# A change to a kernel

A Trainium2 kernel in raw Bass. Each change is traced through the code before it is run; then its result is given, and at the end why.

## The inputs

From the reference program:

~~~python
D_MODEL = 1024
BATCH = 1
SEQ = 512
DEPTH = 1
CHUNK = 64
HEAD_DIM = 64
N_HEADS_FOX = 8
N_HEADS_CHUNK = 8
WIDTH_FOX = N_HEADS_FOX * HEAD_DIM
WIDTH_CHUNK = N_HEADS_CHUNK * HEAD_DIM
LEFT_CHUNKS = 8
BAND_CHUNKS = LEFT_CHUNKS + 1
REL_CLIP = 128
Q_BLOCK = 128
D_FF = 2816
CONV_WIDTH = 3
LN_EPS = 1e-5
N_MOD = 6
PROJ_SIZES = (WIDTH_FOX, WIDTH_FOX, WIDTH_FOX, N_HEADS_FOX,
              WIDTH_CHUNK, WIDTH_CHUNK, WIDTH_CHUNK, D_MODEL, D_MODEL)
PROJ_COLS = sum(PROJ_SIZES)
N_META = 16
EPS = 1e-6
ATT_HEADS = 8
ATT_KV_HEADS = 2
ATT_HEAD_DIM = 64
WINDOW = 128
WINDOW_CHUNKS = WINDOW // CHUNK
GLA_HEADS = 4
GLA_DK = 64
GLA_DV = 128
GLA_GATE_RANK = 16
GLA_GATE_TEMP = 16.0
ATT_Q = ATT_HEADS * ATT_HEAD_DIM
ATT_KV = ATT_KV_HEADS * ATT_HEAD_DIM
GLA_QK = GLA_HEADS * GLA_DK
GLA_V = GLA_HEADS * GLA_DV
SPLITS = (ATT_Q, ATT_KV, ATT_KV, GLA_QK, GLA_QK, GLA_V, GLA_V, GLA_GATE_RANK, D_MODEL, D_MODEL)
_drawn_inputs = setup_inputs
def setup_inputs(seed=0):
    out = dict(first_inputs(seed))
    for name, value in second_inputs(seed + 1).items():
        if name != "x":
            out[name + "_2"] = value
    return out
def setup_inputs(seed=0):
    import zlib
    import numpy as np
    out = dict(_drawn_inputs(seed))
    spreads = {}
    factors = {'rel_bias': 4.532,
     'conv_b': 8.0,
     'b_ada': 5.327,
     'ln1_b': 4.207,
     'ln2_b': 4.463,
     'ffn1_norm_2': 5.965,
     'mix_norm_2': 4.459,
     'gla_gate_b_2': 4.647,
     'gla_out_norm_2': 23.419,
     'att_sinks_2': 64.0,
     'ffn2_norm_2': 21.76}
    for name, (base, spread) in spreads.items():
        noise = np.random.default_rng([zlib.crc32(name.encode()), seed]).standard_normal(out[name].shape)
        drawn = base * np.exp(spread * noise) if base else spread * noise
        out[name] = __import__('jax').numpy.asarray(drawn.astype(out[name].dtype))
    for name, factor in factors.items():
        out[name] = (out[name] * factor).astype(out[name].dtype)
    return out
~~~

## The kernel

This version passes the check below. Parts that the changes do not touch are left out, as marked.

~~~python
from contextlib import ExitStack
import concourse.bass as bass
from concourse import mybir
FP32 = mybir.dt.float32
F32R = mybir.dt.float32r
BF16 = mybir.dt.bfloat16
ACT = mybir.ActivationFunctionType
ALU = mybir.AluOpType
AX = mybir.AxisListType
P = 128
D = 1024
KT = D // P
SEQ = 512
META = 16
TOK = SEQ + META
# ... lines 16 to 18 left out
HEADS = 8
# ... lines 20 to 24 left out
GLA_CHUNKS = SEQ // CHUNK
RANK = 16
ADA = 6 * KT
# ... lines 28 to 33 stand in the diff
ALPHA = 2.0 ** 0.25
LN_EPS = 1e-5
RMS_EPS = 1e-6
NEG = -1e30
WC = KT * 2 * P
# ... lines 39 to 42 left out
VECS = [("b_ada", ADA), ("conv_w", 3 * 2 * FT), ("conv_b", 2 * FT), ("ln1_g", KT), ("ln1_b", KT),
        ("ln2_g", KT), ("ln2_b", KT), ("ffn1_norm", KT), ("mix_norm", KT), ("ffn2_norm", KT),
        ("final_norm", KT), ("gla_gate_b", 2), ("gla_out_norm", 1), ("sinks", HEADS), ("b_f", 1)]
VEC_AT = {name: sum(w for _, w in VECS[:i]) for i, (name, _) in enumerate(VECS)}
VEC_COLS = sum(w for _, w in VECS)
# ... lines 48 to 52 left out
FRONT = [("Q", 0, 2), ("K", 0, 4), ("V", 0, 0), ("Q", 1, 3), ("K", 1, 5), ("V", 1, 1),
# ... lines 54 to 85 left out
def slot_of(n, woven=WOVEN):
    done = 0
# ... lines 88 to 119 left out
def build_program(nc, wts, wfg, wlow, wdown, wada, cond, vecs, xT, metaT, gate_w, band_rel, cf, cb, cw, cs, out):
    st, words = plan()
    n_chunks = len(words)
    with ExitStack() as ctx:
# ... lines 124 to 126 left out
        def sem(name):
            if name not in sems:
                sems[name] = ctx.enter_context(nc.semaphore(name))
            return sems[name]
        W_raw = sb("W_raw", [P, 2, WC], FP32)
        W_hi = sb("W_hi", [P, 2, WC], F32R)
        with ExitStack() as over:
            W_first = sb("W_first", [P, 2, WC], FP32, over)
# ... lines 135 to 139 left out
        X = sb("X", [P, KT, TOK], FP32)
        H_hi = sb("H_hi", [P, KT, TOK], F32R)
        with ExitStack() as over:
            SQ = sb("SQ", [P, KT, TOK], FP32, over)
        H_lo = sb("H_lo", [P, KT, TOK], F32R)
        T = sb("T", [P, 3 * 2 * TOK], FP32)
        V = sb("V", [P, VEC_COLS], FP32)
        CF = sb("CF", [P, 3 * P], FP32)
        mod = sb("mod", [P, ADA], FP32)
        mod1 = sb("mod1", [P, ADA], FP32)
        inv_d = sb("inv_d", [P, P], FP32)
        eps_ln = sb("eps_ln", [P, 1], FP32)
# ... lines 152 to 157 left out
        BAND = T[:, 0:2 * D].rearrange("p (h c) -> p h c", h=HEADS)
# ... lines 159 to 164 left out
        with ExitStack() as over:
            N1 = sb("N1", [P, KT, TOK], FP32, over)
            N2 = sb("N2", [P, KT, TOK], FP32, over)
            DEV = sb("DEV", [P, TOK], FP32, over)
            INV = sb("INV", [P, TOK], FP32, over)
# ... lines 170 to 172 left out
        with ExitStack() as over:
# ... lines 174 to 186 left out
            F2 = sb("F2", [P, SEQ], F32R, over)
            silu_c = sb("silu_c", [P, D], FP32, over)
            PICK = sb("PICK", [P, HEADS], F32R, over)
            BAND0 = sb("BAND0", [P, HEADS], FP32, over)
# ... lines 191 to 208 left out
        with ExitStack() as over:
            O2G_hi = sb("O2G_hi", [P, 4, SEQ], F32R, over)
            O2G_lo = sb("O2G_lo", [P, 4, SEQ], F32R, over)
            GB = sb("GB", [P, KT, SEQ], FP32, over)
            KL = sb("KL", [P, NB + 1, 2 * P], FP32, over)
            S = sb("S", [P, 2, GLA_CHUNKS, P], FP32, over)
# ... lines 215 to 218 left out
            GR = sb("GR", [P, GLA_HEADS, SEQ], FP32, over)
# ... lines 220 to 244 left out
        def vec(name, k=0, n=1):
            return V[:, bass.ds(k + VEC_AT[name], n)]
# ... lines 247 to 294 left out
        C_SQUARE, C_SPREAD, C_DEV1, C_INV1, C_SHIFT, C_VAR2, C_DEV2, C_INV2, C_MEAN, C_CROSS, C_VAR1, C_POWER = range(12)
# ... lines 296 to 302 left out
        SC_IN = INV[:, 0:12 * NB].rearrange("p (c b) -> p c b", b=NB)
        def first_step(k, what):
            return 4 * (k // 2) + 2 * (what == "hi") + k % 2 + 1
# ... lines 306 to 309 left out
            def sem(self, what):
                return sem(f"{self.family}_{what}")
# ... lines 312 to 328 left out
            def reach(self, what, value):
                return self.sem(what), value + sum(m.count(what) for m in norms[:self.number] if m.family == self.family)
# ... lines 331 to 351 left out
        norms = [
            Norm(0, META, SEQ, True, modv1("sc1"), modv("sh1"), "H", None),
            Norm(1, META, SEQ, True, vv("ln1_g"), vv("ln1_b"), "X", "out1"),
            Norm(2, META, SEQ, True, modv1("sc2"), modv("sh2"), "H", 1),
            Norm(3, META, SEQ, True, vv("ln2_g"), vv("ln2_b"), "X", "down1"),
# ... lines 357 to 359 left out
            Norm(7, META, SEQ, False, vv("final_norm"), None, "N", "down3"),
        ]
# ... lines 362 to 368 stand in the diff
                eng.wait_ge(sem("residual"), RESIDUAL[n.src_ready] + k + 1)
        def kv_at(m, n):
# ... lines 371 to 381 left out
        def og_of(m):
            return (TC, LL)[m][:, :, 0:SEQ]
# ... lines 384 to 391 stand in the diff
            after = words[s.c + 2 * n]
            def round_of(i, step, size):
# ... lines 394 to 398 left out
            with eng.Fori(0, n - 1) as i:
                round_of(i, 2, s.words[0])
            round_of(n - 1, 2, after)
        def walk(eng, split, s, n, per, body, after_first=None, ahead=False):
# ... lines 403 to 430 left out
        def _(sp):
            def load(src, c):
                if not (c.step == 0 and c.base < 2):
                    sp.wait_ge(w_lo, (c + -1).n)
                n = src.shape[-1]
                sp.dma_start(W_raw[:, c.odd, 0:n], src).then_inc(w_loaded[c.odd], 16)
            def pick(arr, n):
                return arr[bass.ds(n, 1)].rearrange("o p n -> (o p) n")
            def load_stage(name):
# ... lines 440 to 452 left out
                if name in ("merge1", "merge2"):
                    first = 13 if name == "merge1" else 82
                    for m in range(4):
                        for k in range(2):
                            load(pick(wts, first + 3 * m + k), At(s.c + 2 * m + k))
                    return
                arr = wdown if s.words[0] == WD else wts
                plain = [w for w in s.words if w == s.words[0]]
                with sp.Fori(0, len(plain) // 2) as i:
                    for k in range(2):
                        load(pick(arr, 2 * i + (s.at + k)), At(s.c + k, 2, i))
            def load_ada(g):
# ... lines 465 to 477 stand in the diff
            for name, _, _ in STAGES[1:]:
                load_stage(name)
            for k in range(KT):
                sp.wait_ge(*RMS_OUT.reach("done", k + 1))
                sp.dma_start(out[:, k, :], N2[:, k, 0:SEQ]).then_inc(sem("stored"), 16)
            sp.wait_ge(sem("stored"), 16 * KT)
        @block.gpsimd
# ... lines 485 to 502 stand in the diff
                    hi = H_hi[:, k, n.at:n.at + n.tok].bitcast(FP32)
                    pool.wait_ge(sem("pair_whole"), k + 1)
                    nc.gpsimd.tensor_tensor(H_lo[:, k, n.at:n.at + n.tok], source(k), hi, ALU.subtract).then_inc(n.sem("done"), 1)
# ... lines 506 to 508 left out
            small_load(RESET[:, :], cs, "mix_const_loaded")
            small_load(CW[:, :], cw, "mix_const_loaded")
            small_load(GW[:, :], gate_w, "mix_const_loaded")
            pool.wait_ge(sem("mix_const_loaded"), 48)
        @block.tensor
        def _(pe):
# ... lines 515 to 577 left out
            def statistic(n, bank, tile_of, ready, done):
# ... lines 579 to 582 left out
                last.then_inc(done, 1)
# ... lines 584 to 651 left out
            def front_project(s, k, ready=None):
# ... lines 653 to 666 left out
                else:
                    for m in range(2):
                        for kt in range(KT):
# ... lines 670 to 673 left out
                            xh, xl = H_hi[:, kt, META:TOK], H_lo[:, kt, META:TOK]
# ... lines 675 to 679 left out
            def first_projections():
                def tile(k, kt):
                    for m in range(2):
# ... lines 683 to 691 stand in the diff
                        if kt == KT - 1:
                            last.then_inc(w_used, 1)
                    if kt == 1:
                        last.then_inc(sem("first_quarter"), 1)
            def win_scores(t):
                pair = [(score_bank(u), *win_unit(u)) for u in (t, t + 1)]
                i = pair[0][5]
                w, at, q = win_width(i), KEYS_AT[i], slice(i * P, (i + 1) * P)
# ... lines 700 to 782 left out
            def column_norm(n, after):
# ... lines 784 to 790 left out
                column_sums(n, "two", ST[0:HEAD, :], SC)
            def column_sums(n, where, rows, cols):
                for k in range(KT):
                    pe.wait_ge(*n.reach("squared", k + 1))
                    r = 32 * (k % 2)
# ... lines 796 to 801 stand in the diff
                    last = nc.tensor.transpose(PS[:, 5, blk * HEAD:(blk + 1) * HEAD], rows[:, blk * P:(blk + 1) * P], ident[0:HEAD, 0:HEAD])
                last.then_inc(sem("norm_turned"), 1)
                keep_clock(bank, waits[1])
                pe.wait_ge(sem("norm_column"), COLUMNS[where] + 3)
                spread(cols).then_inc(sem("norm_spread"), 1)
                keep_clock(bank, waits[2])
            def first_norm():
                n = LN_IN
                for j in range(KT // 2):
# ... lines 811 to 817 stand in the diff
                    last = mm(PS[:, 7, blk * P:(blk + 1) * P], cols[:, C_INV1, blk:blk + 1].to_broadcast([P, P]), ident,
                              start=True, stop=True)
# ... lines 820 to 1086 left out
            pe.wait_ge(sem("consts"), 1)
            first_norm()
            first_projections()
            s = st["forget"]
# ... lines 1091 to 1096 stand in the diff
            s = st["first"]
# ... lines 1098 to 1104 stand in the diff
                    next(dense, None)
            for _ in dense:
                pass
# ... lines 1108 to 1132 left out
        def _(act):
            def activate(*a, **kw):
                return nc.scalar.activation(*a, **kw)
            def split(c, size, free=False):
# ... lines 1137 to 1139 left out
                activate(W_hi[:, c.odd, 0:size], W_raw[:, c.odd, 0:size], ACT.Copy).then_inc(w_hi, 1)
            def used(c):
                act.wait_ge(w_used, (c + 1).n)
# ... lines 1143 to 1149 stand in the diff
                    wait_src(act, n, k)
                    activate(N1[:, k, 0:n.tok], n.src(k), ACT.Square).then_inc(n.sem("squared"), 1)
            def square_of(k):
# ... lines 1153 to 1159 left out
            def late_root(n):
                act.wait_ge(*n.reach("variance", 1))
                activate(halves(RS[:, 0:n.tok], n.tok), n.spread(n.late_bank), ACT.Sqrt, bias=eps_rms[:, :]
                         ).then_inc(n.sem("deviation"), 1)
            def norm(n, between=lambda: None, before_root=lambda: None, after_tile=lambda k: None):
                if n.center:
                    for k in range(KT):
                        act.wait_ge(*n.reach("centred", k + 1))
                        activate(SQ[:, k, 0:n.tok], n.centred(k), ACT.Square).then_inc(n.sem("squared"), 1)
                else:
# ... lines 1170 to 1176 stand in the diff
                activate(halves(DEV[:, 0:n.tok], n.tok), n.spread(6), ACT.Sqrt, bias=(eps_ln if n.center else eps_rms)[:, :]
                         ).then_inc(n.sem("deviation"), 1)
# ... lines 1179 to 1181 left out
                for k in range(KT):
                    act.wait_ge(*n.reach("scaled", k + 1))
                    dst = H_hi[:, k, n.at:n.at + n.tok] if n.to == "H" else n.src(k)
# ... lines 1185 to 1188 left out
                    ins.then_inc(n.sem("rounded" if n.to == "H" else "done"), 1)
# ... lines 1190 to 1192 left out
            def front_steps():
                for t in range(UNITS + 5):
# ... lines 1195 to 1203 left out
                    if t < UNITS:
# ... lines 1205 to 1208 left out
                        activate(PR[:, t % 3, 0:w], score_bank(t)[:, 0:w], ACT.Exp, bias=fstat[:, 0, t:t + 1],
                                 accum_out=fstat[:, 1, t:t + 1]).then_inc(sem("f_prob"), 1)
                    v = t - 4
                    if v >= 0 and v % (2 * NB) == 2 * NB - 1:
# ... lines 1213 to 1219 stand in the diff
                what, g, _ = FRONT[k]
                used(At(chunk_of(k)))
                src = PS[:, front_bank(k, 0):front_bank(k, 0) + 2, :]
                if what == "G":
                    retire(activate(GA[:, 2 * g:2 * g + 2, :], src, ACT.Copy), s, At(k))
                elif what == "V":
                    activate(VF[g].rearrange("p b h e -> p (b h) e"), src.rearrange("p m (b e) -> p (m b) e", e=HEAD), ACT.Copy
# ... lines 1227 to 1230 left out
            def front_dense(s):
                for k in range(LEAD, len(FRONT)):
# ... lines 1233 to 1236 left out
                    if k == LEAD + 4:
                        activate(EXCH[:, :], exch, ACT.Copy)
                        act.wait_ge(sem("band_bias"), 1)
                        activate(BAND_hi[:, :, :], BAND, ACT.Copy).then_inc(sem("band_hi"), 1)
# ... lines 1241 to 1244 left out
            def back_query(g):
                act.wait_ge(sem("att_q_raw"), g + 1)
                activate(WQH[:, 2 * g:2 * g + 2, :], GR[:, 2 * g:2 * g + 2, :], ACT.Copy, scale=QSCALE).then_inc(sem("att_q_hi"), 1)
# ... lines 1248 to 1252 left out
            def back_values():
# ... lines 1254 to 1256 left out
                activate(both[0:META, SEQ:SEQ + P], PS[0:META, TURNED, 0:P], ACT.Copy).then_inc(sem("att_v_hi"), 1)
# ... lines 1258 to 1291 left out
            def win_steps():
                for t in range(WIN_UNITS + 5):
# ... lines 1294 to 1305 left out
                    if t < WIN_UNITS:
# ... lines 1307 to 1311 left out
                        activate(PRW[:, t % 3, 0:w], score_bank(t)[:, 0:w], ACT.Exp, bias=stat[:, 0, t:t + 1],
                                 accum_out=stat[:, 1, t:t + 1]).then_inc(sem("att_prob"), 1)
                        activate(stat[:, 4, t:t + 1], vec("sinks", h), ACT.Exp, bias=stat[:, 0, t:t + 1]).then_inc(sem("att_sink"), 1)
                    v = t - 4
                    if v >= 0 and v % (2 * NB) == 2 * NB - 1:
                        pair = v // (2 * NB)
                        act.wait_ge(sem("att_pv"), 2 * pair + 2)
                        activate(O2A_hi[:, pair, :], PS[:, PVOUT, :], ACT.Copy).then_inc(sem("att_ohi"), 1)
# ... lines 1320 to 1331 left out
            def gla_steps():
                for t in range(GLA_STEPS):
# ... lines 1334 to 1339 left out
                    for m, at in ((0, 10), (1, 17)):
# ... lines 1341 to 1353 left out
                        if t == at + 8:
                            act.wait_ge(sem("og_gated"), m + 1)
                            activate(O2G_hi[:, 2 * m:2 * m + 2, :], og_of(m), ACT.Copy).then_inc(sem("o2_hi"), 1)
# ... lines 1357 to 1381 left out
            def merge_one(name, gate, m_hi):
                s = st[name]
                def body(i, step, k):
# ... lines 1385 to 1398 left out
                    else:
                        act.wait_ge(sem("merged_sum"), rnd + (MERGED[name] + 1))
                        activate(m_hi[:, bass.ds(2 * rnd, 2), :], TC[:, :, 0:SEQ], ACT.Copy).then_inc(sem("merged_hi"), 1)
                walk(act, split, s, 2, 4, body)
            def up_first(name):
# ... lines 1404 to 1417 left out
                def hidden(i):
                    act.wait_ge(sem("hidden_prod"), i + 2)
                    activate(G_hi[:, bass.ds(i * 2, 2), 0:SEQ], TC[:, :, 0:SEQ], ACT.Copy).then_inc(sem("hidden_hi"), 1)
                walk_ahead(act, split, s, FH, body, hidden)
            def up_second(name, tok, n, squares_left):
# ... lines 1423 to 1427 left out
                def body(i, step, k):
# ... lines 1429 to 1431 left out
                    else:
                        act.wait_ge(sem("hidden_prod"), i + (HIDDEN[name] + 2))
                        activate(G_hi[:, bass.ds(i * 2, 2), 0:tok], TC[:, :, 0:tok], ACT.Copy).then_inc(sem("hidden_hi"), 1)
                walk(act, split, s, FH, 2, body, root)
            def column_norm(n, after_tile):
# ... lines 1437 to 1439 left out
                act.wait_ge(sem("norm_column"), COLUMNS["two"] + 2)
                activate(SC[:, C_DEV1, :], SC[:, C_VAR1, :], ACT.Sqrt, bias=eps_ln[:, :]).then_inc(n.sem("deviation"), 1)
                for k in range(KT):
                    act.wait_ge(*n.reach("scaled", k + 1))
                    activate(n.src(k), N2[:, k, 0:SEQ], ACT.Identity, bias=n.bias(k)).then_inc(n.sem("done"), 1)
# ... lines 1445 to 1449 left out
            def first_norm():
                n = LN_IN
# ... lines 1452 to 1460 stand in the diff
                    for k in (2 * two, 2 * two + 1):
                        act.wait_ge(*n.reach("rounded", first_step(k, "tile")))
                        activate(H_hi[:, k, META:TOK], N2[:, k, 0:SEQ], ACT.Copy).then_inc(n.sem("rounded"), 1)
            def out_norm():
# ... lines 1465 to 1469 left out
                activate(SC[:, C_DEV1, :], PS[:, 0:NB, 0], ACT.Sqrt, bias=eps_rms[:, :]).then_inc(n.sem("deviation"), 1)
            def pair_norm():
                one_, two = LN_1, LN_MID
# ... lines 1473 to 1476 left out
                activate(SC[:, C_DEV1, :], SC[:, C_VAR1, :], ACT.Sqrt, bias=eps_ln[:, :]).then_inc(one_.sem("deviation"), 1)
                act.wait_ge(sem("norm_column"), COLUMNS["pair"] + 8)
                activate(SC[:, C_DEV2, :], SC[:, C_VAR2, :], ACT.Sqrt, bias=BS[:, 3:4]).then_inc(one_.sem("deviation"), 1)
                for k in range(KT):
                    act.wait_ge(*one_.reach("scaled", 2 * k + 2))
                    activate(H_hi[:, k, META:TOK], N1[:, k, 0:SEQ], ACT.Identity, bias=two.bias(k)).then_inc(two.sem("rounded"), 1)
                    activate(N1[:, k, 0:SEQ], N1[:, k, 0:SEQ], ACT.Identity, bias=two.bias(k)).then_inc(sem("pair_whole"), 1)
                    activate(one_.src(k), N2[:, k, 0:SEQ], ACT.Identity, bias=one_.bias(k))
            def scale_residual(name, n, per):
                s = st[name]
# ... lines 1487 to 1493 stand in the diff
            def only_split(name, n, per):
# ... lines 1495 to 1505 stand in the diff
            for k in range(2):
                split(At(k + 2), words[k + 2], free=True)
# ... lines 1508 to 1510 left out
            activate(W_hi[:, 0, WF:WC], W_raw[:, 0, WF:WC], ACT.Copy).then_inc(sem("v_part"), 1)
# ... lines 1512 to 1520 left out
            act.wait_ge(sem("fox_scan"), 1)
            for at in (0, HEAD):
# ... lines 1523 to 1529 stand in the diff
            pair_norm()
            up_first("up1")
# ... lines 1532 to 1557 left out
        def _(dve):
            vector = nc.vector
            def split(c, size):
                dve.wait_ge(w_hi, (c + 1).n)
                vector.tensor_tensor(W_lo[:, c.odd, 0:size], W_raw[:, c.odd, 0:size],
                                     W_hi[:, c.odd, 0:size].bitcast(FP32), ALU.subtract).then_inc(w_lo, 1)
            def used(c):
                dve.wait_ge(w_used, (c + 1).n)
            def late_tile(n, k):
                dve.wait_ge(*n.reach("rounded", k + 1))
                vector.scalar_tensor_tensor(out=H_lo[:, k, n.at:n.at + n.tok], in0=n.src(k), scalar=n.gain(k),
                                            in1=H_hi[:, k, n.at:n.at + n.tok].bitcast(FP32), op0=ALU.mult, op1=ALU.subtract
                                            ).then_inc(n.sem("done"), 1)
# ... lines 1571 to 1581 left out
            def add_square(k):
# ... lines 1583 to 1586 left out
                vector.tensor_tensor(square_tile(0), square_tile(0), square_tile(k), ALU.add).then_inc(n.sem("added"), 1)
# ... lines 1588 to 1593 left out
            def leave(n, k):
                dve.wait_ge(*n.reach("rounded", k + 1))
                hi = H_hi[:, k, n.at:n.at + n.tok].bitcast(FP32)
# ... lines 1597 to 1602 left out
                ins.then_inc(n.sem("done"), 1)
            def norm(n, between=lambda: None, before_scale=lambda: None, after_tile=lambda k: None):
                if n.center:
                    dve.wait_ge(*n.reach("mean", 1))
                    for k in range(KT):
                        vector.tensor_tensor(halves(n.centred(k), n.tok), halves(n.src(k), n.tok), n.spread(4),
                                             ALU.subtract).then_inc(n.sem("centred"), 1)
# ... lines 1610 to 1614 left out
                for k in range(KT):
                    vector.scalar_tensor_tensor(out=N2[:, k, 0:n.tok], in0=n.centred(k), scalar=n.gain(k),
                                                in1=INV[:, 0:n.tok], op0=ALU.mult, op1=ALU.mult
                                                ).then_inc(n.sem("done" if n.to == "N" else "scaled"), 1)
# ... lines 1619 to 1648 left out
            def front_rest(s, k):
# ... lines 1650 to 1658 left out
                if what == "Q":
                    ins = vector.scalar_tensor_tensor(out=QL[g][:, :, :], in0=src, scalar=QSCALE,
                                                      in1=QH[g][:, :, :].bitcast(FP32), op0=ALU.mult, op1=ALU.subtract)
                else:
                    ins = vector.tensor_tensor(KR[g][:, :, :], src, KH[g][:, :, :].bitcast(FP32), ALU.subtract)
                ins.then_inc(sem("f_out_lo"), 1)
                dve.wait_ge(sem("f_out_lo"), k + 1)
# ... lines 1666 to 1676 stand in the diff
                for k in range(LEAD, len(FRONT)):
                    start = slot_of((k - LEAD) * TILE_MMS)
                    yield start + 2
# ... lines 1680 to 1682 left out
                    if ada < ADA:
# ... lines 1684 to 1703 left out
            def scaled_pair(s, k, dst, done):
# ... lines 1705 to 1707 left out
                vector.tensor_tensor(dst[:, 2 * g:2 * g + 2, :], PS[:, bank:bank + 2, :], root_twice(), ALU.mult).then_inc(sem(done), 1)
            def freed(k, done, value):
                dve.wait_ge(sem(done), value)
# ... lines 1711 to 1746 left out
            def back_sums():
                dve.wait_ge(sem("gate_log"), 2)
                dve.wait_ge(sem("gate_min"), 2)
                vector.tensor_tensor(TA[:, :, :], TA[:, :, :], TB[:, :, :], ALU.subtract).then_inc(sem("gate_logsig"), 1)
# ... lines 1751 to 1882 left out
            def scaled_gate(s, k):
                what, g, _ = BACK[k]
                dst, done = (GR, "gr_raw") if what == "gr" else (GB, "gate_kept")
# ... lines 1886 to 1979 left out
            def out_squares():
                for k in range(1, KT - 1):
# ... lines 1982 to 1984 left out
                    vector.tensor_tensor(SQ[:, 0, 0:SEQ], SQ[:, 0, 0:SEQ], SQ[:, k, 0:SEQ], ALU.add).then_inc(sem("presummed"), 1)
            def column_rows(n, rows):
                dve.wait_ge(*n.reach("variance", 1))
                vector.tensor_copy(rows[:, :], PS[0:HEAD, 6, :]).then_inc(sem("norm_rows"), 1)
            def column_total(where, cols):
                dve.wait_ge(sem("norm_turned"), TURNS[where] + 1)
                vector.tensor_copy(cols[:, C_MEAN:C_POWER + 1, :].rearrange("p (h c) b -> p h c b", h=2), turned()
                                   ).then_inc(sem("norm_column"), 1)
                dve.wait_ge(sem("norm_column"), COLUMNS[where] + 1)
                vector.tensor_tensor(cols[:, C_VAR1, :], cols[:, C_VAR1, :], cols[:, C_MEAN, :], ALU.add).then_inc(sem("norm_column"), 1)
            def column_inverse(n, cols):
                dve.wait_ge(*n.reach("deviation", 1))
                vector.reciprocal(cols[:, C_INV1, :], cols[:, C_DEV1, :]).then_inc(sem("norm_column"), 1)
            def column_norm(n, after_tile):
                dve.wait_ge(*n.reach("mean", 1))
                for k in range(KT):
                    vector.tensor_tensor(n.centred(k), n.src(k), PS[:, 1, :], ALU.subtract).then_inc(n.sem("centred"), 1)
# ... lines 2002 to 2004 left out
                dve.wait_ge(sem("norm_spread"), SPREADS["two"] + 1)
# ... lines 2006 to 2012 left out
            def out_norm():
# ... lines 2014 to 2017 left out
                for k in range(KT):
                    vector.scalar_tensor_tensor(out=N2[:, k, 0:SEQ], in0=n.src(k), scalar=n.gain(k), in1=PS[:, 7, :],
                                                op0=ALU.mult, op1=ALU.mult).then_inc(n.sem("done"), 1)
# ... lines 2021 to 2040 left out
            def pair_residual():
# ... lines 2042 to 2044 left out
                for k in range(4):
# ... lines 2046 to 2052 left out
                    for m in range(2):
                        f = 2 * k + m
                        vector.scalar_tensor_tensor(out=n.src(f), in0=pview(At(k), m, SEQ)[:, 0, :], scalar=modv1("g1")(f),
                                                    in1=n.src(f), op0=ALU.mult, op1=ALU.add).then_inc(sem("residual"), 1)
                    dve.wait_ge(sem("residual"), 2 * k + 2)
                    dve.sem_inc(psum_free[k % 2], 1)
                    if k == 0:
                        vector.tensor_tensor(total, n.src(0), n.src(1), ALU.add).then_inc(sem("presummed"), 1)
                    elif k < 3:
                        for f in (2 * k, 2 * k + 1):
                            dve.wait_ge(sem("presummed"), PRESUMMED["out1"] + f - 1)
                            vector.tensor_tensor(total, total, n.src(f), ALU.add).then_inc(sem("presummed"), 1)
            def pair_norm():
                one_, two = LN_1, LN_MID
                dve.wait_ge(*one_.reach("mean", 1))
                for k in range(KT):
                    vector.tensor_tensor(N1[:, k, 0:SEQ], one_.src(k), PS[:, 1, :], ALU.subtract).then_inc(one_.sem("centred"), 1)
# ... lines 2070 to 2092 left out
                for k in range(KT):
# ... lines 2094 to 2100 left out
                    vector.scalar_tensor_tensor(out=N1[:, k, 0:SEQ], in0=N2[:, k, 0:SEQ], scalar=BC[:, 0, k:k + 1], in1=PS[:, 1, :],
                                                op0=ALU.add, op1=ALU.subtract).then_inc(sem("shifted"), 1)
# ... lines 2103 to 2137 left out
            def up_second(name, tok, n):
# ... lines 2139 to 2151 left out
                        dve.wait_ge(sem("hidden_prod"), i + (HIDDEN[name] + 2))
                        hidden_rest(name, i, tok)
                walk(dve, split, s, FH, 2, body, lambda: late_root(n, lambda: split(At(s.c + 2), WC)))
# ... lines 2155 to 2211 stand in the diff
                vector.tensor_scalar(mod1[:, c0:c1], mod[:, c0:c1], 1.0, None, ALU.add).then_inc(sem(done), 1)
            vector.memset(one[:, :], 1.0)
# ... lines 2214 to 2221 stand in the diff
            for k in range(2):
                split(At(k + 2), words[k + 2])
# ... lines 2224 to 2227 left out
            vector.tensor_tensor(W_lo[:, 0, WF:WC], W_raw[:, 0, WF:WC], W_hi[:, 0, WF:WC].bitcast(FP32), ALU.subtract)
# ... lines 2229 to 2237 left out
            vector.tensor_tensor(F[:, 0, :], F[:, 0, :], F[:, 1, :], ALU.subtract).then_inc(sem("gate_logsig"), 1)
            dve.wait_ge(sem("gate_logsig"), 1)
            vector.tensor_tensor_scan(F[:, 2, :], one[0:HEADS, :].to_broadcast([HEADS, SEQ]), F[:, 0, :], 0.0,
                                      ALU.mult, ALU.subtract).then_inc(sem("fox_scan"), 1)
# ... lines 2242 to 2275 left out
            for k in range(4):
                split(At(s.c + k + 1), words[s.c + k + 1])
                used(At(s.c + k))
                for t in (2 * k, 2 * k + 1):
                    x = X[:, t, META:TOK]
                    vector.tensor_tensor(x, PS[:, 4 * (k % 2) + 2 * (t % 2), :], x, ALU.add).then_inc(sem("residual"), 1)
# ... lines 2282 to 2288 left out
def kernel(**inputs):
# ... lines 2290 to 2299 left out
    def cols(v):
# ... lines 2301 to 2315 left out
    wts = []
# ... lines 2317 to 2337 left out
    reach = (kpos // CHUNK <= qpos // CHUNK) & (kpos // CHUNK >= qpos // CHUNK - 2)
# ... lines 2339 to 2373 left out
~~~

## The check

Each version is built for the chip and then run in the instruction-level simulator with its race detector on. The run must end, and the outputs must be finite and agree with the reference within bounds. A version can fail by a data race, a semaphore race, a deadlock, NaN or inf, wrong values, a read of memory that it has not written, or a refusal by the build. The simulator fills memory that was never written with NaN and refuses most reads of bytes that still belong to an earlier tile.

## Change 1, to the kernel above

~~~diff
--- before.py
+++ after.py
@@ -28,6 +28,7 @@
 ADA_FIRST = 2 * KT
 ADA_GROUPS = ((0, 2), (8, 10), (2, 4), (10, 12), (4, 6), (12, 14), (6, 8), (14, 16))
 ADA_LOW = 4
+ADA_POOL = (0, 1, 3, 5, 7)
 ADA_WOVEN = ADA_FIRST + 2
 ADA_BAND = ADA_FIRST + 8
 ADA_PAIR = 6
@@ -362,7 +363,7 @@
         LN_IN, LN_1, LN_MID, LN_2, RMS_1, RMS_MIX, RMS_2, RMS_OUT = norms
         def wait_src(eng, n, k):
             if n.src_ready is None:
-                eng.wait_ge(sem(f"x_loaded{k // 4}"), 16)
+                eng.wait_ge(sem(f"x_loaded{k // 2}"), 16)
             elif isinstance(n.src_ready, int):
                 eng.wait_ge(*norms[n.src_ready].reach("done", k + 1))
             else:
@@ -384,8 +385,6 @@
         squares = KL.rearrange("p b c -> p (b c)")[:, 0:2 * SEQ].rearrange("p (h t) -> p h t", h=2)
         def ada_ahead(t):
             return A_low[:, t, :] if t < ADA_LOW else A_high[:, t - ADA_LOW, :]
-        def first_mod(tile, s0, g):
-            return tile[:, 0:ADA_FIRST].rearrange("p (s k) -> p s k", s=2)[:, s0:2, 2 * g:2 * g + 2]
         def retire(ins, s, b):
             return ins.then_inc(psum_free[b.odd], 1)
         def walk_ahead(eng, split, s, n, body, tail):
@@ -465,13 +464,18 @@
                 t0, t1 = ADA_GROUPS[g]
                 dst = A_low[:, t0:t1, :] if t0 < ADA_LOW else A_high[:, t0 - ADA_LOW:t1 - ADA_LOW, :]
                 sp.dma_start(dst, wada[t0:t1].rearrange("s p n -> p s n")).then_inc(sem(f"ada_ahead{g}"), 16)
-            for h in range(2):
-                sp.dma_start(X[:, 4 * h:4 * h + 4, META:TOK], xT[:, 4 * h:4 * h + 4, :]).then_inc(sem(f"x_loaded{h}"), 16)
+            def load_first(half):
+                cols = slice(half * WC // 2, (half + 1) * WC // 2)
+                for k in range(2):
+                    sp.dma_start(W_first[:, k, cols], pick(wts, FRONT[k][2])[:, cols]).then_inc(sem(f"first_loaded{half}"), 16)
+            for j in range(KT // 2):
+                sp.dma_start(X[:, 2 * j:2 * j + 2, META:TOK], xT[:, 2 * j:2 * j + 2, :]).then_inc(sem(f"x_loaded{j}"), 16)
             sp.dma_start(silu_c[:, :], cond).then_inc(sem("cond_loaded"), 16)
-            for g in range(4):
-                load_ada(g)
+            for half in range(2):
+                for g in (2 * half, 2 * half + 1):
+                    load_ada(g)
+                load_first(half)
             for k in range(2):
-                sp.dma_start(W_first[:, k, :], pick(wts, FRONT[k][2])).then_inc(sem(f"first_loaded{k}"), 16)
                 sp.sem_inc(w_loaded[k], 16)
             for g in range(4, 8):
                 load_ada(g)
@@ -485,18 +489,43 @@
         def _(pool):
             def small_load(dst, src, name):
                 pool.dma_start(dst, src).then_inc(sem(name), 16)
-            small_load(V[:, :], vecs, "vec_loaded")
+            def first_low(k):
+                n = LN_IN
+                pool.wait_ge(*n.reach("rounded", first_step(k, "hi")))
+                nc.gpsimd.tensor_tensor(H_lo[:, k, META:TOK], N2[:, k, 0:SEQ], H_hi[:, k, META:TOK].bitcast(FP32), ALU.subtract
+                                        ).then_inc(n.sem("done"), 1)
+            def first_shifts(g):
+                for t in ADA_POOL:
+                    if t // 2 == g:
+                        pool.wait_ge(sem(f"ada_ahead{2 * g}"), 16)
+                        nc.gpsimd.tensor_tensor(ada_ahead(t), ada_ahead(t), silu_c[:, :], ALU.mult).then_inc(sem("ada_product"), 1)
+                if g:
+                    first_low(2 * g - 2)
+                    pool.wait_ge(sem("ada_used"), 3 * g)
+                pool.wait_ge(sem("ada_summed"), g + 2)
+                shift = mod[:, 2 * g:2 * g + 2]
+                nc.gpsimd.tensor_tensor(shift, shift, vec("b_ada", 2 * g, 2), ALU.add).then_inc(sem("mod_shift"), 1)
+                if g:
+                    first_low(2 * g - 1)
+            pool.wait_ge(sem("x_loaded3"), 16)
+            small_load(V[:, :], vecs, "const_loaded")
             small_load(CF[:, :], cf, "const_loaded")
             small_load(CB[:, :], cb, "const_loaded")
+            pool.wait_ge(sem("silu_c"), 1)
+            pool.wait_ge(sem("const_loaded"), 48)
+            for g in range(KT // 2):
+                first_shifts(g)
+            for k in (KT - 2, KT - 1):
+                first_low(k)
             rows = bass.AP(tensor=band_rel.tensor, offset=0, ap=[[1, P], [3 * P, HEADS], [1, 2 * P]])
             for t in range(ADA_FIRST, ADA):
-                pool.wait_ge(sem("ada_used"), max(t - 1, ADA_FIRST))
+                pool.wait_ge(sem("ada_used"), max(t - 1, ADA_FIRST) - len(ADA_POOL))
                 small_load(A_ring[t % 2][:, :], wada[t], f"ada_loaded{t % 2}")
                 if t == ADA_BAND:
                     small_load(BAND, rows, "band_loaded")
             pool.wait_ge(sem("f_pv"), 2 * HEADS)
             small_load(X[:, :, META:TOK], xT, "x_again")
-            small_load(X[:, :, 0:META], metaT, "meta_loaded")
+            small_load(X[:, :, 0:META], metaT, "x_again")
             def low_parts(n, source):
                 for k in range(KT):
                     pool.wait_ge(*n.reach("rounded", k + 1))
@@ -683,9 +712,9 @@
                         a = kt * 2 * P + m * P
                         last = mm(PS[:, front_bank(k, m), :], W_first[:, k, a:a + P], N2[:, kt, 0:SEQ], start=kt == 0, stop=kt == KT - 1)
                     return last
-                for k in range(2):
-                    pe.wait_ge(sem(f"first_loaded{k}"), 16)
                 for kt in range(KT):
+                    if kt % 4 == 0:
+                        pe.wait_ge(sem(f"first_loaded{kt // 4}"), 32)
                     pe.wait_ge(*LN_IN.reach("rounded", first_step(kt, "tile")))
                     for k in range(2):
                         last = tile(k, kt)
@@ -796,6 +825,8 @@
                     last = mm(PS[r:r + 32, 6, :], inv_d[:, 0:32], SQ[:, k, 0:SEQ], start=k < 2, stop=k >= KT - 2, skip_group_check=True)
                 last.then_inc(n.sem("variance"), 1)
                 bank, waits = {"in": (3, (3, 6, 5)), "two": (0, (2, 2, 12))}[where]
+                if where == "in":
+                    pe.wait_ge(sem("const_loaded"), 48)
                 keep_clock(bank, waits[0])
                 pe.wait_ge(sem("norm_rows"), TURNS[where] + 1)
                 for blk in range(NB):
@@ -811,7 +842,6 @@
                     pe.wait_ge(sem("presummed"), PRESUMMED["in"] + j + 1)
                     last = mm(PS[:, 4, :], inv_d[:, :], N2[:, j, 0:SEQ], start=j == 0, stop=j == KT // 2 - 1)
                 last.then_inc(n.sem("mean"), 1)
-                pe.wait_ge(sem("const_loaded"), 32)
                 column_sums(n, "in", ST_IN, SC_IN)
             def spread(cols):
                 for blk in range(NB):
@@ -1091,6 +1121,7 @@
             for half in range(2):
                 c = At(s.c + half)
                 chunk_ready(c)
+                pe.wait_ge(*LN_IN.reach("done", 4 * half + 4))
                 last = feature_tile([(score_bank(1), (META, SEQ))], c.odd, 0, P, range(4 * half, 4 * half + 4),
                                     H_hi, H_lo, start=half == 0, stop=half == 1)
                 last.then_inc(w_used, 1)
@@ -1098,7 +1129,7 @@
             for k in range(2, LEAD):
                 for _ in front_project(s, k):
                     pass
-            pe.wait_ge(sem("const_loaded"), 32)
+            pe.wait_ge(sem("const_loaded"), 48)
             dense = (mark for k in range(LEAD, len(FRONT)) for mark in front_project(s, k))
             for t, _ in enumerate(front_steps()):
                 for _ in range(WOVEN[t]):
@@ -1143,7 +1174,7 @@
             def late_tile(n, k):
                 wait_src(act, n, k)
                 if n is RMS_1 and k == 0:
-                    act.wait_ge(sem("meta_loaded"), 16)
+                    act.wait_ge(sem("x_again"), 32)
                 activate(H_hi[:, k, n.at:n.at + n.tok], n.src(k), ACT.Copy, scale=n.gain(k)).then_inc(n.sem("rounded"), 1)
             def late_squares(n, ks):
                 for k in ks:
@@ -1170,7 +1201,7 @@
                     for k in range(KT):
                         wait_src(act, n, k)
                         if n is RMS_1 and k == 0:
-                            act.wait_ge(sem("meta_loaded"), 16)
+                            act.wait_ge(sem("x_again"), 32)
                         activate(SQ[:, k, 0:n.tok], n.src(k), ACT.Square).then_inc(n.sem("squared"), 1)
                 before_root()
                 act.wait_ge(*n.reach("variance", 1))
@@ -1213,7 +1244,7 @@
                         pair = v // (2 * NB)
                         act.wait_ge(sem("f_pv"), 2 * pair + 2)
                         if pair == ADA_PAIR:
-                            act.wait_ge(sem("ada_used"), ADA)
+                            act.wait_ge(sem("ada_used"), ADA - len(ADA_POOL))
                         activate(O_hi[:, pair, :], PS[:, PVOUT, :], ACT.Copy).then_inc(sem("f_ohi"), 1)
                     yield
             def front_out(s, k):
@@ -1452,9 +1483,20 @@
                 for k in range(KT):
                     act.wait_ge(*n.reach("centred", k + 1))
                     activate(SQ[:, k, 0:SEQ], n.src(k), ACT.Square).then_inc(n.sem("squared"), 1)
+                def sum_up(i):
+                    t = ADA_POOL[i]
+                    act.wait_ge(sem("ada_product"), i + 1)
+                    activate(ada_ahead(t), ada_ahead(t), ACT.Copy, accum_out=mod[:, t:t + 1]).then_inc(sem("ada_summed"), 1)
+                act.wait_ge(sem("consts"), 1)
+                activate(SC_IN[:, C_SHIFT, 0:1], eps_ln[:, :], ACT.Sqrt)
+                sum_up(0)
                 act.wait_ge(sem("norm_column"), COLUMNS["in"] + 2)
                 activate(SC_IN[:, C_DEV1, :], SC_IN[:, C_VAR1, :], ACT.Sqrt, bias=eps_ln[:, :]).then_inc(n.sem("deviation"), 1)
+                sum_up(1)
                 for two in range(KT // 2):
+                    if two:
+                        sum_up(two + 1)
+                    act.wait_ge(sem("mod_shift"), two + 1)
                     for k in (2 * two, 2 * two + 1):
                         act.wait_ge(*n.reach("scaled", k + 1))
                         activate(N2[:, k, 0:SEQ], N2[:, k, 0:SEQ], ACT.Identity, bias=n.bias(k)).then_inc(n.sem("rounded"), 1)
@@ -1487,7 +1529,7 @@
                 def body(i, step, k):
                     if k == 0:
                         if name == "out1":
-                            act.wait_ge(sem("x_again"), 16)
+                            act.wait_ge(sem("x_again"), 32)
                         activate(X[:, bass.ds(i * (KT // n), KT // n), META:TOK], X[:, bass.ds(i * (KT // n), KT // n), META:TOK],
                                  ACT.Copy, scale=ALPHA).then_inc(sem(f"{name}_alpha"), 1)
                 walk(act, split, s, n, per, body, ahead=name == "down1")
@@ -1495,11 +1537,10 @@
                 walk(act, split, st[name], n, per, lambda i, step, k: None)
             act.wait_ge(sem("cond_loaded"), 16)
             activate(silu_c[:, :], silu_c[:, :], ACT.Silu).then_inc(sem("silu_c"), 1)
-            act.wait_ge(sem("vec_loaded"), 16)
             act.sem_inc(w_hi, 2)
             first_norm()
-            act.wait_ge(sem("const_loaded"), 32)
-            act.wait_ge(sem("fox_zero"), 2)
+            act.wait_ge(sem("const_loaded"), 48)
+            act.wait_ge(sem("consts"), 3)
             for at in range(0, P, 32):
                 ins = activate(PICK[at:at + HEADS, :], ident[0:HEADS, 0:HEADS], ACT.Copy)
             s = st["first"]
@@ -1523,7 +1564,7 @@
                 ins = activate(F2[at:at + HEADS, :], F[:, 2, :], ACT.Copy)
             ins.then_inc(sem("fox_decay_hi"), 1)
             weave(front_steps(), front_dense(s))
-            act.wait_ge(sem("ada_used"), ADA)
+            act.wait_ge(sem("ada_used"), ADA - len(ADA_POOL))
             merge_one("merge1", GA, M_hi)
             scale_residual("out1", 2, 2)
             split(At(st["up1"].c + 1), WC)
@@ -1666,11 +1707,11 @@
                 dve.sem_inc(psum_free[k % 2], 1)
             def band_bias():
                 dve.wait_ge(sem("band_loaded"), 16)
-                vector.tensor_copy(BAND0[:, :], BAND[:, :, 0]).then_inc(sem("band_far"), 1)
-                dve.wait_ge(sem("band_far"), 1)
+                vector.tensor_copy(BAND0[:, :], BAND[:, :, 0]).then_inc(sem("band_near"), 1)
+                dve.wait_ge(sem("band_near"), 1)
                 vector.tensor_tensor(BAND, BAND, BAND0[:, :].rearrange("p (h o) -> p h o", o=1).to_broadcast([P, HEADS, 2 * P]),
                                      ALU.subtract).then_inc(sem("band_near"), 1)
-                dve.wait_ge(sem("band_near"), 1)
+                dve.wait_ge(sem("band_near"), 2)
                 vector.memset(BAND[CHUNK:P, :, P + CHUNK:2 * P], NEG).then_inc(sem("band_bias"), 1)
             def front_dense(s):
                 ada = ADA_WOVEN
@@ -2155,57 +2196,47 @@
             def dot(t, w):
                 vector.scalar_tensor_tensor(out=w, in0=w, scalar=1.0, in1=silu_c[:, :], op0=ALU.mult, op1=ALU.mult,
                                             accum_out=mod[:, t:t + 1]).then_inc(sem("ada_used"), 1)
-            def take_first(n0, n1):
-                for n in range(n0, n1):
-                    t = ADA_GROUPS[n // 2][0] + n % 2
-                    if n % 2 == 0:
-                        dve.wait_ge(sem(f"ada_ahead{n // 2}"), 16)
+            def take_first(*rows):
+                for t in rows:
+                    dve.wait_ge(sem(f"ada_ahead{t % KT // 2 * 2 + t // KT}"), 16)
                     dot(t, ada_ahead(t))
             def take_ada(t0, t1):
                 for t in range(t0, min(t1, ADA)):
                     dve.wait_ge(sem(f"ada_loaded{t % 2}"), 16 * ((t - ADA_FIRST) // 2 + 1))
                     dot(t, A_ring[t % 2][:, :])
-            def first_modulation(g):
-                dve.wait_ge(sem("ada_used"), 4 * (g + 1))
-                vector.tensor_tensor(first_mod(mod, 0, g), first_mod(mod, 0, g),
-                                     first_mod(V[:, VEC_AT["b_ada"]:VEC_AT["b_ada"] + ADA], 0, g), ALU.add
-                                     ).then_inc(sem("mod_first_sum"), 1)
-                dve.wait_ge(sem("mod_first_sum"), g + 1)
-                vector.tensor_scalar(first_mod(mod1, 1, g), first_mod(mod, 1, g), 1.0, None, ALU.add).then_inc(sem("mod_first"), 1)
+            def first_scales(g):
+                cols = slice(KT + 2 * g, KT + 2 * g + 2)
+                dve.wait_ge(sem("ada_used"), 3 * g + 2)
+                vector.scalar_tensor_tensor(out=mod1[:, cols], in0=mod[:, cols], scalar=1.0, in1=vec("b_ada", KT + 2 * g, 2), op0=ALU.add,
+                                            op1=ALU.add).then_inc(sem("mod_first"), 1)
                 dve.wait_ge(sem("mod_first"), g + 1)
             def first_norm():
                 n = LN_IN
                 dve.sem_inc(w_lo, 2)
                 for j in range(KT // 2):
-                    dve.wait_ge(sem(f"x_loaded{j // 2}"), 16)
+                    dve.wait_ge(sem(f"x_loaded{j}"), 16)
                     vector.tensor_tensor(N2[:, j, 0:SEQ], n.src(2 * j), n.src(2 * j + 1), ALU.add).then_inc(sem("presummed"), 1)
                 dve.wait_ge(*n.reach("mean", 1))
                 for k in range(KT):
                     vector.tensor_tensor(n.src(k), n.src(k), PS[:, 4, :], ALU.subtract).then_inc(n.sem("centred"), 1)
                 dve.wait_ge(sem("silu_c"), 1)
-                take_first(0, 1)
+                take_first(KT)
                 column_rows(n, ST_IN)
-                take_first(1, 2)
                 column_total("in", SC_IN)
-                take_first(2, 3)
                 column_inverse(n, SC_IN)
-                take_first(3, 4)
-                dve.wait_ge(sem("vec_loaded"), 16)
-                first_modulation(0)
+                take_first(KT + 1)
+                dve.wait_ge(sem("const_loaded"), 48)
+                first_scales(0)
                 dve.wait_ge(sem("norm_spread"), SPREADS["in"] + 1)
                 for two in range(KT // 2):
                     if two:
-                        take_first(4 * two, 4 * two + 4)
-                        first_modulation(two)
+                        take_first(2 * two, KT + 2 * two, KT + 2 * two + 1)
+                        first_scales(two)
                     for k in (2 * two, 2 * two + 1):
                         vector.scalar_tensor_tensor(out=N2[:, k, 0:SEQ], in0=n.centred(k), scalar=n.gain(k), in1=PS[:, 7, :],
                                                     op0=ALU.mult, op1=ALU.mult).then_inc(n.sem("scaled"), 1)
-                for k in range(KT):
-                    dve.wait_ge(*n.reach("rounded", first_step(k, "hi")))
-                    vector.tensor_tensor(H_lo[:, k, META:TOK], N2[:, k, 0:SEQ], H_hi[:, k, META:TOK].bitcast(FP32), ALU.subtract
-                                         ).then_inc(n.sem("done"), 1)
             def modulation(c0, c1, done):
-                dve.wait_ge(sem("ada_used"), c1)
+                dve.wait_ge(sem("ada_used"), c1 - len(ADA_POOL))
                 vector.tensor_tensor(mod[:, c0:c1], mod[:, c0:c1], vec("b_ada", c0, c1 - c0), ALU.add
                                      ).then_inc(sem(done + "_sum"), 1)
                 dve.wait_ge(sem(done + "_sum"), 1)
@@ -2214,8 +2245,8 @@
             vector.memset(eps_ln[:, :], LN_EPS)
             vector.memset(eps_rms[:, :], RMS_EPS)
             vector.memset(inv_d[:, :], 1.0 / D).then_inc(sem("consts"), 1)
-            vector.memset(F2[:, :].bitcast(FP32), 0.0).then_inc(sem("fox_zero"), 1)
-            vector.memset(PICK[:, :].bitcast(FP32), 0.0).then_inc(sem("fox_zero"), 1)
+            vector.memset(F2[:, :].bitcast(FP32), 0.0).then_inc(sem("consts"), 1)
+            vector.memset(PICK[:, :].bitcast(FP32), 0.0).then_inc(sem("consts"), 1)
             first_norm()
             s = st["first"]
             dve.wait_ge(sem("first_quarter"), 1)
~~~

### Trace

1. Diff hunks in order.
- `ADA_POOL` names rows 0, 1, 3, 5, 7.
- `wait_src`: `x_loaded{k // 2}`, four semaphores. `first_mod` is removed.
- SP: X in four DMAs; W_first in two column halves, both k on `first_loaded{half}`; `load_ada` interleaved.
- Pool: row products, shift adds, H_lo (`first_low`); V, CF, CB share `const_loaded`; ring thresholds drop by 5; metaT moves to `x_again`.
- PE: `first_loaded` 32, `const_loaded` 48, a `done` wait in forget.
- ACT: `x_again` 32, `ada_used` less 5, `sum_up`, a spare Sqrt, `consts` 3 for `fox_zero`.
- DVE: `band_near` counts 1 and 2, `take_first(*rows)`, `first_scales`, H_lo loop removed, memsets increment `consts`.

2. X loads. Tile k lies in DMA k//2; `2 * j:2 * j + 2` and the DVE wait `x_loaded{j}` match. For k=0, 5, 7 the indices are 0, 2, 3. One DMA per semaphore, waited at 16.

3. W_first. WC = 8·2·128 = 2048, so half 0 is columns 0..1023. Tile kt reads `kt * 2 * P + m * P`: kt=3 ends at 1023, kt=4 begins at 1024. Two DMAs give 32 and PE waits 32 at kt 0 and 4. The Trainium skill warns that an intermediate value of a semaphore shared by two DMAs proves nothing; 32 is the full total here.

4. Other merged DMA semaphores. `const_loaded` has three DMAs, and every printed wait is 48. `x_again` has two, with waits of 32 in `late_tile`, `norm` and out1. The removed `vec_loaded` wait on ACT matters only for V: its LN_IN bias comes from mod through `mod_shift`, and DVE waits 48 before `first_scales`. Ident is needed by PE's transposes; the 48 wait stands before `keep_clock` and the block transposes.

5. Row accounting. DVE takes 8, 9, then 2, 10, 11, then 4, 12, 13, then 6, 14, 15: eleven, plus five on Pool makes 16. The index `t % KT // 2 * 2 + t // KT` gives 1 for row 8, 2 for row 2, 3 for row 10 and 7 for row 15, matching ADA_GROUPS. `first_scales(g)` waits 3g+2: 2, 5, 8, 11, each exactly at its last scale row. Pool's `3 * g` for g=1, 2, 3 is 3, 6, 9, met by rows 2, 4, 6.
`ada_summed` g+2 is 2, 3, 4, 5: rows 0 and 1, then 3, 5, 7. `ada_product` i+1 follows the same order. Pool's `ada_ahead{2 * g}` holds rows 2g and 2g+1. The later thresholds minus 5 remain equivalent.

6. Does mod1 get the right value? (mod + 1) + b_ada replaces (mod + b_ada) + 1, with only rounding different. The scale columns of mod itself stay without bias; LN_IN takes its gain from `modv1("sc1")`, so mod1 is what matters. ACT's accum columns, Pool's shift columns and DVE's columns are disjoint between their waits.

7. Can the three engines block each other? ACT `sum_up(0)` needs product 1: Pool needs `silu_c` (issued earlier on ACT), x_loaded3, constants and ada_ahead0. No later ACT work is in that chain. DVE then does `column_total`; ACT takes deviation and does `sum_up(1)`; Pool sees `ada_summed` 2 and gives `mod_shift` 1.
Trip two=0: ACT rounds tiles 0 and 1 to `rounded` 1, 2 and copies at 3, 4. Pool g=1 issues row 3's product before `first_low(0)`, which waits `first_step(0,"hi")` = 3. ACT `sum_up(2)` can therefore finish. DVE does row 2 after its scaled 2, so `ada_used` 3 arrives and `mod_shift` 2 follows.
Trip g=3: product 7, `first_low(4)` waits 8+2+0+1 = 11, produced by ACT at two=2 after `mod_shift` 3. Tiles 6 and 7 wait 15 and 16, ACT's last. The cycle does not close.

8. H_lo's new order. Tiles leave Pool as 0, 1, 2, ..., 7; `LN_IN.reach("done", 4 * half + 4)` on PE is therefore 4 for tiles 0..3 and 8 for tiles 4..7. Formerly the DVE program order before `w_lo` protected PE; the explicit wait replaces it. Later `front_project` calls follow the second wait on the PE queue. Could consecutive Pool instructions see another Q7 core's stale partitions? Each op reads the same partition it writes, and mod is read after semaphore waits. The skill's warning on core order concerns other cores' partitions.

9. SQ was placed in an overlay just before H_lo. Pool writes H_lo only after `rounded`, which follows scaled, the spread and the variance matmuls that read SQ. Ordered.

10. Which removed waits did DVE lose? Its H_lo loop waited for all sixteen `rounded` steps. Its next printed writes are W_lo through `split`, gated by `first_quarter` and by `w_hi` c+1 = 3. ACT raises that only in its own split after first_norm, so ACT's row sums are finished. `first_quarter` covers columns 0..511 of W_first; DMA half 1 writes from 1024 onward.

11. Does Pool's late read of N2 tiles 6 and 7 meet an overwrite? Front outputs may be placed over N2; the layout of lines 174 to 186 and the first `front_out` calls are left out. ACT's writes were on another engine than the H_lo reads in the earlier version too, so a layout or wait had to cover that pair. Whether DVE's own first QL or KR write is ordered after Pool's reads cannot be seen. After forget, the `done` 8 wait orders everything depending on PE. No printed line shows a clash.

12. Ring loads at t=16 follow `first_low(7)` on Pool, hence ACT's last row sum and Pool's own products. With `ada_used` 11 the DVE rows are done as well. Nothing is overwritten early.

13. Legality. Pool's operands are SBUF only; the F32R output of a subtract also occurs in `low_parts`. Copy with `accum_out` takes the accumulator that Exp already uses; ACTIVATE gives it for any function. The spare Sqrt reads eps_ln after `consts` 1 and writes SC_IN column C_SHIFT=4. `column_total` writes columns 8..11 and C_INV1=3, C_DEV1=2 are apart, so the value is unused.

14. `consts`: DVE increments in queue order; wait 1 is met by inv_d first and 3 only after F2 and PICK. `band_near` 1 then 2 is on one engine in sequence. Neither wait can be met by the wrong increment.

15. Weighing: counts, dependencies and renamed semaphores close. The riskiest new access is Pool's read of N2 and write of H_lo, closed for PE by `pe.wait_ge(*LN_IN.reach("done", 4 * half + 4))`; a DVE overwrite of N2 in unseen lines remains a possible race. The forecast is a pass.

Verdict before the run: it passes the check (chance of passing: 71 in 100).

### Result

The version passed the check. It also gave the right result on a Trainium2 chip.

## Why change 1 passed

A near version failed with a data race:

~~~text
RaceCondition: Single-core race (core 0)
READ(H_lo) without proper synchronization with prior op WRITE(H_lo) which is Pool instruction #23, but this READ is only synchronized with Pool instructions through #22.
Prior Instruction I-446 :  PL TensorTensor wait:S[norm_rounded]>=12 out=[dt.float32r@H_lo_set+2656:[[4224, 128], [1, 512]]] in=[dt.float32@N2_set+2640:[[4224, 128], [1, 512]], dt.float32@H_hi_set+2656:[[4224, 128], [1, 512]]] op=AluOpType.subtract  update:S[norm_done]++1
[cut]
~~~

From that version to this one:

~~~diff
--- before.py
+++ after.py
@@ -1122,4 +1122,5 @@
                 c = At(s.c + half)
                 chunk_ready(c)
+                pe.wait_ge(*LN_IN.reach("done", 4 * half + 4))
                 last = feature_tile([(score_bank(1), (META, SEQ))], c.odd, 0, P, range(4 * half, 4 * half + 4),
                                     H_hi, H_lo, start=half == 0, stop=half == 1)
~~~

The change moves the H_lo subtractions from DVE to Pool. The easiest break is PE's forget projection, which reads `H_lo` for tiles `range(4 * half, 4 * half + 4)`. The rule comes from the code and message: PE must wait, directly or through another engine, on a semaphore that Pool raises after the write, because the writes no longer stand in DVE's queue ahead of its later `w_lo` increments. The earlier protection was likely that DVE's H_lo loop preceded its splits; `chunk_ready` is left out.

The kept line is `pe.wait_ge(*LN_IN.reach("done", 4 * half + 4))`. It waits for 4, then 8, and Pool raises `done` once per tile, in order 0 to 7.

The near version lacked only that line. Its message names a write waiting `S[norm_rounded]>=12`, which is `first_step(5, "hi")` = 8 + 2 + 1 + 1. Offset 2656 = 5 * 528 + 16 confirms tile 5. The printed part of the message does not name the reading instruction; the added wait shows that it is on PE, and it was ordered only through Pool #22; likely that is the last `mod_shift` add, which ACT awaits before rounding tiles 6 and 7, and which Pool issues immediately before `first_low(5)`. So tiles 0 to 4 were likely covered indirectly, and the value 8 for half 1 is the wait that matters for 5, 6 and 7.

The trace in hindsight. The forecast was right. Step 8 decided it: it counts `done` 4 for tiles 0..3 and 8 for tiles 4..7, and says that the explicit wait replaces DVE's program order. Step 8's account of the former protection rests on `chunk_ready`, which is left out. It does not notice that `mod_shift` already orders the earlier tiles, so that tile 5 is the first one exposed. Step 11 left open a DVE overwrite of N2 in unseen lines; the pass settles that for the simulator's race detector, and the chip run gave the right result.

To carry over. When the producer of a buffer moves to another engine, check that each reader waits on a semaphore raised after the last write it needs; a chain through a neighbouring increment may cover only the earlier tiles.
